# A change to a kernel

A Trainium2 kernel in Tile. Each change is traced through the code before it is run; then its result is given, and at the end why.

## The inputs

From the reference program:

~~~python
D_MODEL = 1024
BATCH = 1
SEQ = 256
DEPTH = 2
N_MIXERS = 4
PLE_DIM = 256
ALPHA = (2 * DEPTH) ** 0.25
BETA = (8 * DEPTH) ** -0.25
LN_EPS = 1e-5
RMS_EPS = 1e-6
FOX_HEADS = 16
FOX_HEAD_DIM = D_MODEL // FOX_HEADS
Q_BLOCK = 128
LRU_WIDTH = 1280
LRU_BLOCKS = 10
LRU_BLOCK_DIM = LRU_WIDTH // LRU_BLOCKS
LRU_CONV = 4
LRU_C = 8.0
CONF_KERNEL = 31
GDN_HEADS = 8
GDN_HEAD_DIM = D_MODEL // GDN_HEADS
GDN_CONV = 4
GDN_CHUNK = 64
D_FF = 2816
N_EXPERTS = 8
TOP_K = 2
D_EXPERT = 3584
MOE_BLOCK = 256
N_FOX = len(range(0, DEPTH, N_MIXERS))
N_LRU = len(range(1, DEPTH, N_MIXERS))
N_CONV = len(range(2, DEPTH, N_MIXERS))
N_GDN = len(range(3, DEPTH, N_MIXERS))
N_DENSE = len(range(0, DEPTH, 2))
N_MOE = len(range(1, DEPTH, 2))
kernel_name = "hybrid_fox_rglru_conformer_gdn_moe_trunk"
~~~

The reference program's inputs, by name, type and shape:

~~~text
x: float32 [1, 256, 1024]
p: float32 [2, 1, 256, 256]
ln_mix_g: float32 [2, 1024]
ln_mix_b: float32 [2, 1024]
ln_ffn_g: float32 [2, 1024]
ln_ffn_b: float32 [2, 1024]
ple_w: float32 [2, 256, 1024]
ple_gate_w: float32 [2, 1024, 1024]
fox_w_in: float32 [1, 1024, 3088]
fox_b_f: float32 [1, 16]
fox_w_out: float32 [1, 1024, 1024]
lru_w_in: float32 [1, 1024, 2560]
lru_conv_w: float32 [1, 4, 1280]
lru_conv_b: float32 [1, 1280]
lru_w_a: float32 [1, 10, 128, 128]
lru_b_a: float32 [1, 1280]
lru_w_x: float32 [1, 10, 128, 128]
lru_b_x: float32 [1, 1280]
lru_lambda: float32 [1, 1280]
lru_w_out: float32 [1, 1280, 1024]
cv_w_in: float32 [0, 1024, 2048]
cv_b_in: float32 [0, 2048]
cv_dw_w: float32 [0, 31, 1024]
cv_dw_b: float32 [0, 1024]
cv_ln_g: float32 [0, 1024]
cv_ln_b: float32 [0, 1024]
cv_w_out: float32 [0, 1024, 1024]
cv_b_out: float32 [0, 1024]
gdn_w_in: float32 [0, 1024, 4112]
gdn_conv_w: float32 [0, 4, 3072]
gdn_a_log: float32 [0, 8]
gdn_dt_bias: float32 [0, 8]
gdn_norm_g: float32 [0, 128]
gdn_w_out: float32 [0, 1024, 1024]
ffn_w_gu: float32 [1, 1024, 5632]
ffn_w_down: float32 [1, 2816, 1024]
moe_w_router: float32 [1, 1024, 8]
moe_b_router: float32 [1, 8]
moe_w_gu: float32 [1, 8, 1024, 7168]
moe_w_down: float32 [1, 8, 3584, 1024]
~~~

## The kernel

This version passes the check below. Parts that the changes do not touch are left out, as marked.

~~~python
from contextlib import ExitStack
import concourse.bass as bass
import concourse.tile as tile
from concourse import mybir
from concourse._compat import with_exitstack
F32 = mybir.dt.float32
F32R = mybir.dt.float32r
BF16 = mybir.dt.bfloat16
I32 = mybir.dt.int32
U32 = mybir.dt.uint32
AF = mybir.ActivationFunctionType
ALU = mybir.AluOpType
AX = mybir.AxisListType
PSUM = bass.MemoryType.PSUM
P = 128
S = 256
NT = S // P
D = 1024
KD = D // P
ALPHA = 4 ** 0.25
LN_EPS = 1e-5
HEADS = 16
# ... lines 23 to 25 left out
LRU_W = 1280
LRU_B = LRU_W // P
N_EXP = 8
D_EXP = 3584
# ... lines 30 to 38 stand in the diff
    def __init__(self, nc, pool):
# ... lines 40 to 45 stand in the diff
        i = len(self.raws)
        src, _, loads = self.todo[i]
        if self.pool2 is not None and i % (N_RAW + N_RAW2) >= N_RAW:
            raw = self.pool2.tile(list(src.shape), F32, tag="raw2", name=f"raw{i}", bufs=N_RAW2)
        else:
            raw = self.pool.tile(list(src.shape), F32, tag="raw", name=f"raw{i}", bufs=N_RAW)
# ... lines 52 to 54 left out
        self.raws.append(raw)
    def _split_one(self):
        nc, n = self.nc, len(self.parts)
        i, q = divmod(n, 2)
        raw, (src, lo_engine, _) = self.raws[i], self.todo[i]
        half = src.shape[1] // 2
        shape = [P, half, src.shape[2]]
        hi = self.pool.tile(shape, F32R, tag="whi", name=f"whi{n}", bufs=N_PIECE)
        lo = self.pool.tile(shape, F32R, tag="wlo", name=f"wlo{n}", bufs=N_PIECE)
        piece = raw[:, q * half:(q + 1) * half, :]
        nc.scalar.copy(hi, piece)
        lo_engine.tensor_sub(lo, piece, hi.bitcast(F32))
        self.parts.append((hi, lo))
        if q:
            self.raws[i] = None
# ... lines 70 to 78 stand in the diff
        i = 2 * self.used
        halves = self.parts[i], self.parts[i + 1]
        self.parts[i] = self.parts[i + 1] = None
        half = self.todo[self.used][0].shape[1] // 2
        self.used += 1
        def w(k):
            hi, lo = halves[k // half]
            return hi[:, k % half, :], lo[:, k % half, :]
        return w
@with_exitstack
def hybrid_trunk_kernel(ctx: ExitStack, tc: tile.TileContext, x, p, ln_mix_g, ln_mix_b, ln_ffn_g, ln_ffn_b,
                        ple_w, ple_gate_w, fox_w_in, fox_b_f, fox_w_out, lru_w_in, lru_conv_w, lru_conv_b,
                        lru_w_a, lru_b_a, lru_w_x, lru_b_x, lru_lambda, lru_w_out, ffn_w_gu, ffn_w_down,
                        moe_w_router, moe_b_router, moe_w_gu, moe_w_down, out):
    nc = tc.nc
    V, A, T, G = nc.vector, nc.scalar, nc.tensor, nc.gpsimd
    consts = ctx.enter_context(tc.tile_pool(name="consts", bufs=1))
    keep = ctx.enter_context(tc.tile_pool(name="keep", bufs=1))
    wpool = ctx.enter_context(tc.tile_pool(name="wpool", bufs=1))
    ps = ctx.enter_context(tc.tile_pool(name="ps", bufs=1, space=PSUM))
    dense = ExitStack()
    act = dense.enter_context(tc.tile_pool(name="act", bufs=1))
    uid = [0]
    def nm(s):
        uid[0] += 1
        return f"{s}_{uid[0]}"
    def bank(tag):
        return ps.tile([P, 512], F32, tag=tag, name=nm(tag), bufs={"acc": 4, "mm": 2, "tr": 2}[tag])
    def slab(shape, dt=F32):
        return act.tile(shape, dt, tag="slab", name=nm("slab"), bufs=N_SLAB)
    def x_tile():
        return keep.tile([P, D], F32, tag="x", name=nm("x"), bufs=4)
    HALF = [slice(0, 512), slice(512, 1024)]
    TOK = [slice(0, P), slice(P, 2 * P)]
    ws = Stream(nc, wpool)
# ... lines 114 to 117 left out
    def moe_cols(e, up, j, h):
        c = up * D_EXP + 512 * j
        return moe_w_gu[0, e][512 * h:512 * (h + 1), c:c + 512].rearrange("(k p) n -> p k n", p=P)
    def add_ple(i, lo=None):
        ws.add(rows(ple_w[i], 0), lo)
# ... lines 123 to 125 left out
    for g in range(2):
        for part in range(3):
            for c in range(2):
                ws.add(cols(fox_w_in[0], part * D + g * 512 + c * 256), loads=1 if g + part + c else 2)
    for c in range(4):
        ws.add(rows(fox_w_out[0], 256 * c))
    add_ple(0, G)
    NJ = D_FF // 256
    for j in range(NJ):
        ws.add(cols(ffn_w_gu[0], 256 * j), None if j else G)
        ws.add(cols(ffn_w_gu[0], D_FF + 256 * j))
        if 0 < j < NJ - 1:
            ws.add(rows(ffn_w_down[0], 256 * (j - 1)))
    for j in (NJ - 2, NJ - 1):
        ws.add(rows(ffn_w_down[0], 256 * j))
    add_gate(0)
    for j in range(5):
        ws.add(cols(lru_w_in[0], LRU_W + 256 * j))
    for j in range(5):
        ws.add(cols(lru_w_in[0], 256 * j))
    for j in range(5):
        ws.add(rows(lru_w_out[0], 256 * j))
    LAST = N_EXP * NG
    def new_pair(s):
        return 0 < s < LAST and s % (2 * NG) == 0
    def add_gu(s, up):
        if s < LAST:
            ws.add(moe_cols(s // NG, up, s % NG, 0), None if s + up else G)
            ws.add(moe_cols(s // NG, up, s % NG, 1), None if s + up else G)
    def add_down(s):
        if s:
# ... lines 157 to 162 stand in the diff
            add_down(s)
        else:
# ... lines 165 to 172 stand in the diff
        t = x_tile()
# ... lines 174 to 180 stand in the diff
    G.iota(diff_i, pattern=[[1, P]], base=0, channel_multiplier=-1)
    ident = consts.tile([P, P], F32, name="ident")
    V.tensor_scalar(ident, diff_i, 0.0, None, op0=ALU.is_equal)
    ident_r = consts.tile([P, P], F32R, name="ident_r")
    V.tensor_scalar(ident_r, diff_i, 0.0, None, op0=ALU.is_equal)
    ident_b = consts.tile([P, P], BF16, name="ident_b")
    V.tensor_scalar(ident_b, diff_i, 0.0, None, op0=ALU.is_equal)
    triu_ones = consts.tile([P, 2 * P], F32, name="triu_ones")
    V.memset(triu_ones, 1.0)
    V.tensor_scalar(triu_ones[:, 0:P], diff_i, 0.0, None, op0=ALU.is_ge)
    before = consts.tile([P, P], BF16, name="before")
    V.tensor_scalar(before, diff_i, 0.0, None, op0=ALU.is_gt)
    ones_b = consts.tile([P, P], BF16, name="ones_b")
    V.memset(ones_b, 1.0)
    maskc = consts.tile([P, P], BF16, name="maskc")
    V.tensor_scalar(maskc, diff_i, 0.0, NEG, op0=ALU.is_gt, op1=ALU.mult)
    slot_i = consts.tile([P, P], I32, name="slot_i")
    G.iota(slot_i, pattern=[[1, P]], base=0, channel_multiplier=0)
    slots = consts.tile([P, P], F32, name="slots")
# ... lines 200 to 218 stand in the diff
        T.matmul(o, ll, rh, start=False, stop=last)
    def tok_cols(o, xT, w, tb, k0=0, nk=KD, first=True, last=True):
        for k in range(nk):
# ... lines 222 to 237 stand in the diff
                        first and q == 0 and k == 0, last and q == n_p - 1 and k == 1)
    ln_gb = {}
    def load_ln(key, g, b):
        ts = []
        for v in (g, b):
            t = keep.tile([P, D], F32, tag="lngb", name=nm("lngb"), bufs=2)
            nc.sync.dma_start(t, v.rearrange("(o d) -> o d", o=1).broadcast_to([P, D]))
            ts.append(t)
        ln_gb[key] = ts
    def norm_stats(t, n, st):
        V.bn_stats(st[:, n, :], t[:, HALF[n]])
    def norm_apply(t, st, key):
        g, b = ln_gb[key]
        mv = keep.tile([P, 2], F32, tag="lnmv", name=nm("lnmv"), bufs=2)
# ... lines 252 to 262 stand in the diff
        t, st = x_tile(), new_stats()
# ... lines 264 to 271 stand in the diff
            t = keep.tile([P, PLE], F32, tag="praw", name=nm("praw"), bufs=2)
            nc.sync.dma_start(t, p[i, 0, TOK[tb], :])
            ts.append(t)
        return ts
    def p_transpose(ts):
        b = bank("tr")
        for tb in range(NT):
            for k in range(2):
                T.transpose(b[:, k * S + tb * P:k * S + (tb + 1) * P], ts[tb][:, k * P:(k + 1) * P], ident)
        hi = keep.tile([P, 2, S], F32R, tag="pTh", name=nm("pTh"), bufs=1)
        lo = keep.tile([P, 2, S], F32R, tag="pTl", name=nm("pTl"), bufs=1)
        bv = b.rearrange("p (k t) -> p k t", k=2)
        A.copy(hi, bv)
        V.tensor_sub(lo, bv, hi.bitcast(F32))
        return hi, lo
    def ple_proj(pT, new):
        ph, pl = pT
        w = ws.take()
        r = []
        for tb in range(NT):
            t = new()
            for n in range(2):
                b = bank("mm")
                for k in range(2):
                    hi, lo = w(k)
                    mm3(b, ph[:, k, TOK[tb]], pl[:, k, TOK[tb]], hi[:, HALF[n]], lo[:, HALF[n]], k == 0, k == 1)
# ... lines 298 to 311 stand in the diff
                done(tb, n)
    def log1p_exp_neg(z, shape, name):
        def t_(s):
            return consts.tile(shape, F32, name=f"{name}_{s}")
        e, d, q, q2, s = t_("e"), t_("d"), t_("q"), t_("q2"), t_("s")
        V.scalar_tensor_tensor(e, z, -1.0, z, op0=ALU.mult, op1=ALU.min)
        A.activation(e, e, AF.Exp)
# ... lines 319 to 323 left out
        for c in (11, 9, 7, 5, 3, 1):
            V.tensor_mul(s, s, q2)
            V.tensor_scalar_add(s, s, 2.0 / c)
        V.tensor_mul(s, s, q)
# ... lines 328 to 334 stand in the diff
    V.tensor_sub(wf_l, wf_raw, wf_h.bitcast(F32))
    fps = bank("tr")
    for k in range(KD):
        xh, xl = xT[k // 4]
        mm3(fps[:HEADS, 0:S], wf_h[:, k, :], wf_l[:, k, :], xh[:, k % 4, :], xl[:, k % 4, :], k == 0, k == KD - 1)
    fzT = consts.tile([HEADS, S], F32, name="fzT")
    V.tensor_scalar(fzT, fps[:HEADS, 0:S], bf, None, op0=ALU.add)
    fz_ps = bank("tr")
    fzv = fz_ps[:, 0:NT * HEADS].rearrange("p (t h) -> p t h", t=NT)
    for tb in range(NT):
        T.transpose(fzv[:, tb, :], fzT[:, TOK[tb]], ident[:HEADS, :HEADS])
    fz = consts.tile([P, NT, HEADS], F32, name="fz")
    V.tensor_copy(fz, fzv)
    l1 = log1p_exp_neg(fz, [P, NT, HEADS], "lf")
    logf = consts.tile([P, NT, HEADS], F32, name="logf")
    V.scalar_tensor_tensor(logf, fz, 0.0, l1, op0=ALU.min, op1=ALU.subtract)
    cb = bank("tr")
    T.matmul(cb[:HEADS, 0:S], logf[:, 0, :], triu_ones, start=True, stop=False)
    T.matmul(cb[:HEADS, P:S], logf[:, 1, :], triu_ones[:, 0:P], start=False, stop=True)
    cT = consts.tile([HEADS, S], F32, name="cT")
    ncT = consts.tile([HEADS, S], F32, name="ncT")
    V.tensor_copy(cT, cb[:HEADS, 0:S])
    A.mul(ncT, cb[:HEADS, 0:S], -1.0)
    att = ExitStack()
    ap = att.enter_context(tc.tile_pool(name="att", bufs=1))
    def in_proj(g):
        qk = {"q": [], "k": []}
        for which, crow, src in (("q", 64, cT), ("k", 65, ncT)):
            for c in range(2):
                t = slab([P, 4, S])
                G.memset(t[64:128, :, :], 0.0)
                G.memset(t[64:66, :, :], 1.0)
                h0 = g * 8 + c * 4
                nc.sync.dma_start(t[crow:crow + 1, :, :], src[h0:h0 + 4, :])
                w = ws.take()
                tv = t.rearrange("p (t two) s -> p t two s", two=2)
                b = bank("mm")
                bv = b.rearrange("p (t s) -> p t s", t=2)
                for u in range(2):
                    feat_cols(bv[:, u, :], xT, w, u)
                for two in range(2):
                    src_ps = bv[two * 64:(two + 1) * 64, :, :]
                    if which == "q":
                        A.mul(tv[0:64, :, two, :], src_ps, DH ** -0.5)
                    else:
                        V.tensor_copy(tv[0:64, :, two, :], src_ps)
                qk[which].append(t)
        vt = slab([P, NT, 512])
        w0, w1 = ws.take(), ws.take()
        for tb in range(NT):
            b = bank("mm")
# ... lines 386 to 389 left out
    def attend(g, qs, ks, vt, oT):
        for tb in range(NT):
            nk = tb + 1
# ... lines 393 to 397 left out
            for h0 in range(0, 8, hp):
                if h0 % 4 == 0:
                    obs.append(bank("acc"))
                b = bank("mm")
                bv = b.rearrange("p (h s) -> p h s", h=hp)
                for h in range(hp):
                    hh = h0 + h
                    T.matmul(bv[:, h, :], qs[hh // 4][:, hh % 4, TOK[tb]], ks[hh // 4][:, hh % 4, 0:kw],
                             start=True, stop=False)
                    T.matmul(bv[:, h, kw - P:], ident_b, maskc, start=False, stop=True)
                V.tensor_reduce(nmx[:, h0:h0 + hp], bv, axis=AX.X, op=ALU.max, negate=True)
                pr = ap.tile([P, hp, kw], F32, tag="pr", name=nm("pr"), bufs=3)
                for h in range(hp):
                    A.activation(pr[:, h, :], bv[:, h, :], AF.Exp, bias=nmx[:, h0 + h:h0 + h + 1],
                                 accum_out=ssum[:, h0 + h:h0 + h + 1])
                pb = bank("tr")
                pv = pb.rearrange("p (h k q) -> p h k q", h=hp, k=nk)
                for h in range(hp):
                    for k in range(nk):
                        T.transpose(pv[:, h, k, :], pr[:, h, k * P:(k + 1) * P], ident)
                prT = ap.tile([P, hp, nk, P], F32, tag="prT", name=nm("prT"), bufs=3)
                V.tensor_copy(prT, pv)
                for h in range(hp):
                    hh = h0 + h
                    pair = (hh // 2) * P
                    for k in range(nk):
                        T.matmul(obs[-1][:, (hh % 4) * P:(hh % 4 + 1) * P], prT[:, h, k, :], vt[:, k, pair:pair + P],
                                 start=k == 0, stop=k == nk - 1)
            rs = ap.tile([P, 8], F32, tag="rs", name=nm("rs"), bufs=2)
            V.reciprocal(rs, ssum)
            o = ap.tile([P, 512], F32, tag="o", name=nm("o"), bufs=2)
            ov = o.rearrange("p (q two d) -> p q two d", two=2, d=DH)
            rv = rs.rearrange("p (q two) -> p q two", two=2)
            for q, ob in enumerate(obs):
                obv = ob.rearrange("p (a two d) -> p a two d", two=2, d=DH)
                for two in range(2):
                    src = obv.rearrange("p (q w) two d -> p q w two d", w=2)[:, :, two, two, :]
                    V.tensor_mul(ov[:, 2 * q:2 * q + 2, two, :], src,
# ... lines 436 to 439 left out
    p0 = p_load(0)
    load_ln("mix0", ln_mix_g[0], ln_mix_b[0])
    pT = p_transpose(p0)
# ... lines 443 to 445 left out
    att.close()
    def half_parts(yT, c, w):
        hi, lo = yT[c // 2]
        k = 2 * (c % 2)
        return hi[:, k:k + 2, :], lo[:, k:k + 2, :], w
    def accumulators():
        return [[bank("acc") for _ in range(2)] for _ in range(NT)]
    accs = accumulators()
    for c in range(2):
# ... lines 455 to 468 stand in the diff
    chan = consts.tile([80, P], F32, name="chan")
    nc.sync.dma_start(chan[0:40, :], lru_conv_w[0].rearrange("k (c p) -> (k c) p", p=P))
    for n, v in enumerate((lru_conv_b, lru_b_a, lru_b_x, lru_lambda)):
        nc.sync.dma_start(chan[40 + 10 * n:50 + 10 * n, :], v[0].rearrange("(c p) -> c p", p=P))
    wr_raw = consts.tile([P, KD, N_EXP], F32, name="wr_raw")
    nc.sync.dma_start(wr_raw, moe_w_router[0].rearrange("(k p) n -> p k n", p=P))
    br_b = consts.tile([P, N_EXP], F32, name="br_b")
    nc.sync.dma_start(br_b, moe_b_router.broadcast_to([P, N_EXP]))
    wax = []
    for c in range(0, LRU_B, 4):
        n = min(4, LRU_B - c)
        t = slab([P, 2, 4, P])
        for k, w in enumerate((lru_w_a, lru_w_x)):
            nc.sync.dma_start(t[:, k, 0:n, :], w[0][c:c + n].rearrange("n i j -> i n j"))
        wax.append(t)
    ff = ExitStack()
    fp = ff.enter_context(tc.tile_pool(name="ff", bufs=1))
    accs = accumulators()
    def ff_up(j):
        wg, wu = ws.take(), ws.take()
        hh = fp.tile([P, 2, S], F32R, tag="hh", name=nm("hh"), bufs=3)
        hl = fp.tile([P, 2, S], F32R, tag="hl", name=nm("hl"), bufs=3)
        for c in range(2):
            b = bank("mm")
            feat_cols(b[:, 0:S], xT, wg, c)
            feat_cols(b[:, S:2 * S], xT, wu, c)
            sl = fp.tile([P, S], F32, tag="sl", name=nm("sl"), bufs=3)
            A.activation(sl, b[:, 0:S], AF.Silu)
            V.tensor_mul(sl, sl, b[:, S:2 * S])
            A.copy(hh[:, c, :], sl)
            V.tensor_sub(hl[:, c, :], sl, hh[:, c, :].bitcast(F32))
        return hh, hl
    held = ff_up(0)
    for j in range(1, NJ):
        h_new = ff_up(j)
        if j < NJ - 1:
            part = (*held, ws.take())
            for tb in range(NT):
                row_chunks(accs[tb], [part], tb, j == 1, False)
            held = h_new
    parts = [(*held, ws.take()), (*h_new, ws.take())]
    xT = new_xT()
# ... lines 511 to 517 stand in the diff
    b = bank("tr")
    T.transpose(b[:, 0:80], chan, ident[0:80, 0:80])
    ch = consts.tile([P, 80], F32, name="ch")
    V.tensor_copy(ch, b[:, 0:80])
# ... lines 522 to 528 stand in the diff
    V.tensor_add(sp8, sp8, l1)
    V.tensor_scalar_mul(sp8, sp8, -8.0)
    lru = ExitStack()
    lp = lru.enter_context(tc.tile_pool(name="lru", bufs=1))
    GRP = [range(0, 4), range(4, 8), range(8, 10)]
    def blocks():
        t = [slab([P, 4, S]) for _ in range(3)]
# ... lines 536 to 540 left out
    def gates(c):
        b = bank("tr")
        T.matmul(b[:, 0:S], wax[c // 4][:, 0, c % 4, :], us[c], start=True, stop=True)
        T.matmul(b[:, S:2 * S], wax[c // 4][:, 1, c % 4, :], us[c], start=True, stop=True)
        A.activation(rs_[c], b[:, 0:S], AF.Sigmoid, bias=ch[:, 50 + c:51 + c])
        sig.append(A.activation(is_[c], b[:, S:2 * S], AF.Sigmoid, bias=ch[:, 60 + c:61 + c]))
        G.tensor_mul(is_[c], is_[c], us[c])
# ... lines 548 to 579 stand in the diff
                    u, m = ut[q][:, 0:n, :], rt[q][:, 0:n, :]
# ... lines 581 to 587 stand in the diff
                    n = len(grp)
                    m = rt[q][:, 0:n, :]
                    sq_i = A.activation(m, m, AF.Sqrt)
                    V.tensor_mul(it[q][:, 0:n, :], it[q][:, 0:n, :], m)
# ... lines 592 to 601 stand in the diff
            A.activation(ge, gv, AF.Gelu_apprx_tanh)
        for t in range(2):
# ... lines 604 to 615 stand in the diff
    self32 = persist([P, NT, N_EXP], F32, "self32")
    wt = persist([P, NT, N_EXP], F32, "wt")
    posm = persist([P, NT, N_EXP], F32, "posm")
# ... lines 619 to 625 stand in the diff
                T.transpose(b[:, k * P:(k + 1) * P], x3[tb][:, h * 512 + k * P:h * 512 + (k + 1) * P], ident)
            (V.tensor_copy if h else A.copy)(x3T[:, 4 * h:4 * h + 4, :], b.rearrange("p (k t) -> p k t", k=4))
        def small(s, w=N_EXP, dt=F32):
            return consts.tile([P, w], dt, tag=s, name=nm(s), bufs=2)
        lgT_ps = bank("tr")
        for k in range(KD):
            T.matmul(lgT_ps[0:N_EXP, 0:P], wr_raw[:, k, :], x3T[:, k, :], start=k == 0, stop=k == KD - 1)
        lgT = consts.tile([N_EXP, P], F32, tag="lgT", name=nm("lgT"), bufs=2)
        V.tensor_copy(lgT, lgT_ps[0:N_EXP, 0:P])
        lg_ps = bank("tr")
        T.transpose(lg_ps[:, 0:N_EXP], lgT, ident[0:N_EXP, 0:N_EXP])
# ... lines 637 to 648 left out
        if tb:
            T.matmul(o, ones_b, sel[:, 0, :], start=True, stop=False)
        T.matmul(o, before, sel[:, tb, :], start=tb == 0, stop=True)
        V.scalar_tensor_tensor(posm[:, tb, :], o, 1.0, self32[:, tb, :], op0=ALU.add, op1=ALU.mult)
        V.tensor_scalar_add(posm[:, tb, :], posm[:, tb, :], -1.0)
        def weights():
            w1, w2 = small("w1", 1), small("w2", 1)
            V.tensor_sub(w2, mx[:, 1:2], mx[:, 0:1])
            A.activation(w2, w2, AF.Exp)
            V.tensor_scalar_add(w1, w2, 1.0)
            V.reciprocal(w1, w1)
            V.tensor_mul(w2, w2, w1)
            V.tensor_scalar_mul(s1, s1, w1)
            V.scalar_tensor_tensor(wt[:, tb, :], s2, w2, s1, op0=ALU.mult, op1=ALU.add)
        return weights
    pos_ps = bank("mm")
# ... lines 665 to 676 stand in the diff
        A.copy(x3h[tb], x3[tb])
        (V if tb else G).tensor_sub(x3l[tb], x3[tb], x3h[tb].bitcast(F32))
    def gather(e0):
        oh = []
        for tb in range(NT):
            t = mp.tile([P, 2 * CAP], F32R, tag=f"oh{tb}", name=nm("oh"), bufs=1)
            for e in range(2):
                V.tensor_scalar(t[:, e * CAP:(e + 1) * CAP], slots, posm[:, tb, e0 + e:e0 + e + 1], None,
                                op0=ALU.is_equal)
            oh.append(t)
        xe = [(mp.tile([P, 4, S], F32R, tag="xe", name=nm("xe"), bufs=4),
               mp.tile([P, 4, S], F32R, tag="xe", name=nm("xe"), bufs=4)) for _ in range(2)]
        for d in range(KD):
            b = bank(("tr", "mm")[d % 2])
            for part, src in enumerate((x3h, x3l)):
                for tb in range(NT):
                    T.matmul(b[:, part * S:(part + 1) * S], src[tb][:, d * P:(d + 1) * P], oh[tb],
                             start=tb == 0, stop=tb == NT - 1)
            A.copy(xe[d // 4][0][:, d % 4, :], b[:, 0:S])
            V.tensor_copy(xe[d // 4][1][:, d % 4, :], b[:, S:2 * S])
        ohT = []
        for e in range(2):
            b = bank("tr")
            br = b.bitcast(F32R)
            for tb in range(NT):
                T.transpose(br[:, TOK[tb]], oh[tb][:, e * CAP:(e + 1) * CAP], ident_r)
            t = mp.tile([P, S], F32R, tag="ohT", name=nm("ohT"), bufs=4)
            A.copy(t, b[:, 0:S])
            ohT.append(t)
        return xe, ohT
    def moe_gu_half(o, xe, col, k0):
        tok_cols(o, xe, ws.take(), col, k0, 4, k0 == 0, k0 == 4)
    def moe_h_transpose(h):
        b = bank("tr")
        for k in range(4):
            T.transpose(b[:, k * P:(k + 1) * P], h[:, k * P:(k + 1) * P], ident)
        hT = mp.tile([P, 4, P], F32R, tag="hT", name=nm("hT"), bufs=1)
        hTl = mp.tile([P, 4, P], F32R, tag="hTl", name=nm("hTl"), bufs=1)
        bv = b.rearrange("p (k t) -> p k t", k=4)
        A.copy(hT, bv)
        V.tensor_sub(hTl, bv, hT.bitcast(F32))
        return hT, hTl
    def moe_down(y, hT, hTl, j):
        ch_ = [ws.take()]
        for c in range(2):
            for n in range(2):
                for k in range(2):
                    hi, lo = ch_[c](k)
                    mm3(y[n], hT[:, 2 * c + k, :], hTl[:, 2 * c + k, :], hi[:, HALF[n]], lo[:, HALF[n]],
                        j == 0 and c == 0 and k == 0, j == NG - 1 and c == 1 and k == 1)
# ... lines 727 to 748 stand in the diff
            V.tensor_scalar_add(pz, posm[:, tb, e:e + 1], -float(CAP))
            t = lt.tile([P, CAP], F32R, tag=f"oh{tb}", name=nm("oh"), bufs=1)
            V.tensor_scalar(t, slots, pz, None, op0=ALU.is_equal)
            oh.append(t)
        for d in range(KD):
            b = bank("mm")
            for n, src in enumerate((x3h, x3l)):
                for tb in range(NT):
                    T.matmul(b[:, 0:CAP], src[tb][:, d * P:(d + 1) * P], oh[tb],
                             start=n == 0 and tb == 0, stop=n == 1 and tb == NT - 1)
            V.tensor_copy(xe[:, d * CAP:(d + 1) * CAP], b[:, 0:CAP])
        V.memset(y, 0.0)
        for j in range(NG):
            gu = []
            for up in range(2):
# ... lines 764 to 808 stand in the diff
    for tb in range(NT):
        t = x_tile()
        A.mul(t, x3[tb], ALPHA)
        acc.append(t)
    cnt_ps = pos_ps[0:1, 32:32 + N_EXP]
    for tb in range(NT):
        T.matmul(cnt_ps, ones_b[:, 0:1], sel[:, tb, :], start=tb == 0, stop=tb == NT - 1)
    V.tensor_copy(cnt[:, 0:N_EXP], cnt_ps)
    V.tensor_reduce(cnt[:, N_EXP:N_EXP + 1], cnt_ps, axis=AX.X, op=ALU.max)
    h = hT = y = None
    for s in range(LAST + 1):
# ... lines 820 to 824 left out
        if pj == 0:
            y = [bank("acc") for _ in range(2)]
        def down():
            hT = moe_h_transpose(h)
            return hT
        if new_pair(s):
            pairs[e // 2] = gather(e)
            hT = moe_h_transpose(h)
            moe_down(y, *hT, pj)
        if s < LAST:
            xe = pairs[e // 2][0]
            gb = bank("mm")
            moe_gu_half(gb, xe, e % 2, 0)
        if s and not new_pair(s):
            hT = moe_h_transpose(h)
        if s < LAST:
            moe_gu_half(gb, xe, e % 2, 4)
            sl = mp.tile([P, 512], F32, tag="sl", name=nm("sl"), bufs=2)
            A.activation(sl, gb, AF.Silu)
# ... lines 844 to 850 stand in the diff
            moe_gu_half(ub, xe, e % 2, 4)
# ... lines 852 to 860 stand in the diff
        st = new_stats()
        for n in range(2):
            norm_stats(acc[tb], n, st)
        norm_apply(acc[tb], st, "ffn1")
# ... lines 865 to 871 stand in the diff
        "lru_lambda", "lru_w_out", "ffn_w_gu", "ffn_w_down", "moe_w_router", "moe_b_router", "moe_w_gu",
        "moe_w_down"]
_OUTS = [((1, S, D), "float32")]
def kernel(**inputs):
# ... lines 876 to 882 left out
    for name in _INS:
        a = _np.ascontiguousarray(inputs[name])
        arrays[f"in_{name}_dram"] = a
        args.append(nc.dram_tensor(f"in_{name}_dram", a.shape, _mybir.dt.from_np(a.dtype), kind="ExternalInput").ap())
    for i, (shape, dtype) in enumerate(_OUTS):
        dt = _mybir.dt.from_np(_np.dtype(dtype))
        args.append(nc.dram_tensor(f"out_{i}_dram", shape, dt, kind="ExternalOutput").ap())
# ... lines 890 to 894 left out
~~~

## The check

Each version is built for the chip and then run in the instruction-level simulator with its race detector on. The run must end, and the outputs must be finite and agree with the reference within bounds. A version can fail by a data race, a semaphore race, a deadlock, NaN or inf, wrong values, a read of memory that it has not written, or a refusal by the build. The simulator fills memory that was never written with NaN and refuses most reads of bytes that still belong to an earlier tile. Tile gives a tile its slot at its first write; tiles of one tag take their slots in the order in which the code first writes them, while other ready work may be reordered; a deadlock over slots is found when the kernel is built.

## Change 1, to the kernel above

~~~diff
--- before.py
+++ after.py
@@ -30,9 +30,9 @@
 NG = D_EXP // 512
 CAP = 128
 NEG = -1.0e30
-N_RAW = 4
-N_RAW2 = 2
-N_PIECE = 6
+N_RAW = 5
+N_RAW2 = 4
+N_PIECE = 5
 N_SLAB = 16
 LATE_STEP = (N_EXP - 2) * NG + 4
 class Stream:
@@ -40,6 +40,7 @@
         self.nc, self.pool, self.pool2 = nc, pool, None
         self.todo, self.raws, self.parts = [], [], []
         self.used = 0
+        self.limit = None
     def add(self, src, lo=None, loads=1):
         self.todo.append((src, lo or self.nc.vector, loads))
     def _load_one(self):
@@ -70,9 +71,12 @@
     def ahead(self):
         n = len(self.todo)
         ring = N_RAW + (N_RAW2 if self.pool2 is not None else 0)
-        while len(self.raws) < min(n, self.used + N_PIECE // 2 + ring):
+        while len(self.raws) < min(n, self.used + (N_PIECE + 1) // 2 + ring):
             self._load_one()
-        while len(self.parts) < min(2 * n, 2 * self.used + N_PIECE):
+        upto = min(2 * n, 2 * self.used + max(N_PIECE, 2))
+        if self.limit is not None:
+            upto = min(upto, max(self.limit, 2 * self.used + 2))
+        while len(self.parts) < upto:
             self._split_one()
     def take(self):
         self.ahead()
@@ -157,6 +161,7 @@
             e, j = divmod(s - 1, NG)
             ws.add(rows(moe_w_down[0, e], 512 * j))
             ws.add(rows(moe_w_down[0, e], 512 * j + 256))
+    add_ple(1, G)
     for s in range(LAST + 1):
         if not new_pair(s):
             add_gu(s, 0)
@@ -165,8 +170,6 @@
             add_down(s)
             add_gu(s, 0)
         add_gu(s, 1)
-        if s == LAST - 3:
-            add_ple(1)
     add_gate(1)
     xcur = []
     for tb in range(NT):
@@ -174,7 +177,7 @@
         nc.sync.dma_start(t, x[0, TOK[tb], :])
         xcur.append(t)
     wf_raw = consts.tile([P, KD, HEADS], F32, name="wf_raw")
-    A.dma_start(wf_raw, fox_w_in[0][:, 3 * D:].rearrange("(k p) n -> p k n", p=P))
+    nc.sync.dma_start(wf_raw, fox_w_in[0][:, 3 * D:].rearrange("(k p) n -> p k n", p=P))
     bf = consts.tile([HEADS, 1], F32, name="bf")
     A.dma_start(bf, fox_b_f.rearrange("o h -> h o"))
     diff_i = consts.tile([P, P], I32, name="diff_i")
@@ -200,19 +203,26 @@
     V.tensor_copy(slots, slot_i)
     nhalf = consts.tile([P, 1], F32, name="nhalf")
     G.memset(nhalf, -0.5)
+    def splits_after(*ins):
+        with ExitStack() as st:
+            for i in ins:
+                st.enter_context(tc.issue_after(i.ins))
+            ws.limit = None
+            ws.ahead()
     def transposed(get, tb, dst):
         b = bank("tr")
         for k in range(4):
             T.transpose(b[:, k * P:(k + 1) * P], get(k), ident)
         bv = b.rearrange("p (k t) -> p k t", k=4)
         hi, lo = dst
-        A.copy(hi[:, :, TOK[tb]], bv)
-        V.tensor_sub(lo[:, :, TOK[tb]], bv, hi[:, :, TOK[tb]].bitcast(F32))
+        return (A.copy(hi[:, :, TOK[tb]], bv),
+                V.tensor_sub(lo[:, :, TOK[tb]], bv, hi[:, :, TOK[tb]].bitcast(F32)))
     def new_xT():
         return [(slab([P, 4, S], F32R), slab([P, 4, S], F32R)) for _ in range(2)]
     def x_transpose(xt, tb, dst, half=None):
         for h in range(2) if half is None else (half,):
-            transposed(lambda k: xt[:, h * 512 + k * P:h * 512 + (k + 1) * P], tb, dst[h])
+            ins = transposed(lambda k: xt[:, h * 512 + k * P:h * 512 + (k + 1) * P], tb, dst[h])
+        return ins
     def mm3(o, lh, ll, rh, rl, first, last):
         T.matmul(o, lh, rh, start=first, stop=False)
         T.matmul(o, lh, rl, start=False, stop=False)
@@ -222,16 +232,17 @@
             xh, xl = xT[(k0 + k) // 4]
             kk = (k0 + k) % 4
             mm3(o, xh[:, kk, TOK[tb]], xl[:, kk, TOK[tb]], *w(k), first and k == 0, last and k == nk - 1)
-    def feat_cols(o, xT, w, c):
+    def feat_cols(o, xT, w, c, k0=0, nk=KD, first=True, last=True):
         sl = slice(c * P, (c + 1) * P)
-        for k in range(KD):
+        for k in range(k0, k0 + nk):
             xh, xl = xT[k // 4]
             hi, lo = w(k)
-            mm3(o, hi[:, sl], lo[:, sl], xh[:, k % 4, :], xl[:, k % 4, :], k == 0, k == KD - 1)
+            mm3(o, hi[:, sl], lo[:, sl], xh[:, k % 4, :], xl[:, k % 4, :],
+                first and k == k0, last and k == k0 + nk - 1)
     def row_chunks(accs, parts, tb, first, last):
         n_p = len(parts)
-        for n in range(2):
-            for q, (yh, yl, w) in enumerate(parts):
+        for q, (yh, yl, w) in enumerate(parts):
+            for n in range(2):
                 for k in range(2):
                     hi, lo = w(k)
                     mm3(accs[n], yh[:, k, TOK[tb]], yl[:, k, TOK[tb]], hi[:, HALF[n]], lo[:, HALF[n]],
@@ -252,11 +263,12 @@
         V.bn_aggr(mv, st)
         rstd = keep.tile([P, 1], F32, tag="lnrs", name=nm("lnrs"), bufs=2)
         G.tensor_scalar_add(rstd, mv[:, 1:2], LN_EPS)
-        G.tensor_tensor(rstd, rstd, nhalf, op=ALU.pow)
+        ins = G.tensor_tensor(rstd, rstd, nhalf, op=ALU.pow)
         for ns in HALF:
             V.scalar_tensor_tensor(t[:, ns], t[:, ns], mv[:, 0:1], g[:, ns], op0=ALU.subtract, op1=ALU.mult)
         for ns in HALF:
             V.scalar_tensor_tensor(t[:, ns], t[:, ns], rstd, b[:, ns], op0=ALU.mult, op1=ALU.add)
+        return ins
     def new_stats():
         return keep.tile([P, 2, 6], F32, tag="lnst", name=nm("lnst"), bufs=2)
     def residual_norm(accs, xt, key):
@@ -264,8 +276,7 @@
         for n in range(2):
             V.scalar_tensor_tensor(t[:, HALF[n]], xt[:, HALF[n]], ALPHA, accs[n], op0=ALU.mult, op1=ALU.add)
             norm_stats(t, n, st)
-        norm_apply(t, st, key)
-        return t
+        return t, norm_apply(t, st, key)
     def p_load(i):
         ts = []
         for tb in range(NT):
@@ -298,14 +309,14 @@
                 A.copy(t[:, HALF[n]], b)
             r.append(t)
         return r
-    def ple_gate(xs, xT, ple, done):
+    def ple_gate(xs, xT, ple, new_sg, done):
         for n in range(2):
             w0, w1 = ws.take(), ws.take()
             for tb in range(NT):
                 b = bank("mm")
                 tok_cols(b[:, 0:256], xT, w0, tb)
                 tok_cols(b[:, 256:512], xT, w1, tb)
-                sg = keep.tile([P, 512], F32, tag="sg", name=nm("sg"), bufs=2)
+                sg = new_sg()
                 A.activation(sg, b, AF.Sigmoid)
                 V.tensor_mul(sg, sg, ple[tb][:, HALF[n]])
                 V.tensor_add(xs[tb][:, HALF[n]], xs[tb][:, HALF[n]], sg)
@@ -328,7 +339,8 @@
         return s
     xT = new_xT()
     for tb in range(NT):
-        x_transpose(xcur[tb], tb, xT)
+        ins = x_transpose(xcur[tb], tb, xT)
+    splits_after(*ins)
     wf_h = consts.tile([P, KD, HEADS], F32R, name="wf_h")
     wf_l = consts.tile([P, KD, HEADS], F32R, name="wf_l")
     A.copy(wf_h, wf_raw)
@@ -455,14 +467,17 @@
         part = half_parts(oT, c, ws.take())
         for tb in range(NT):
             row_chunks(accs[tb], [part], tb, c == 0, False)
+    ws.limit = 2 * ws.used + 5
     parts = [half_parts(oT, c, ws.take()) for c in (2, 3)]
     xT = new_xT()
     x1 = []
     for tb in range(NT):
         row_chunks(accs[tb], parts, tb, False, True)
-        x1.append(residual_norm(accs[tb], xcur[tb], "mix0"))
+        t, ins = residual_norm(accs[tb], xcur[tb], "mix0")
+        x1.append(t)
         if tb == 0:
             x_transpose(x1[0], 0, xT)
+    splits_after(ins)
     ple = ple_proj(pT, lambda: slab([P, D]))
     x_transpose(x1[1], 1, xT)
     load_ln("ffn0", ln_ffn_g[0], ln_ffn_b[0])
@@ -511,7 +526,8 @@
     x2 = []
     for tb in range(NT):
         row_chunks(accs[tb], parts, tb, False, True)
-        x2.append(residual_norm(accs[tb], x1[tb], "ffn0"))
+        t, ins = residual_norm(accs[tb], x1[tb], "ffn0")
+        x2.append(t)
         x_transpose(x2[tb], tb, xT)
     ff.close()
     load_ln("mix1", ln_mix_g[1], ln_mix_b[1])
@@ -522,7 +538,7 @@
     lam = ch[:, 70:80]
     sp8 = consts.tile([P, LRU_B], F32, name="sp8")
     xT3 = new_xT()
-    ple_gate(x2, xT, ple, lambda tb, n: x_transpose(x2[tb], tb, xT3, n))
+    ple_gate(x2, xT, ple, lambda: slab([P, 512]), lambda tb, n: x_transpose(x2[tb], tb, xT3, n))
     xT = xT3
     l1 = log1p_exp_neg(lam, [P, LRU_B], "sp")
     V.tensor_scalar(sp8, lam, -1.0, 0.0, op0=ALU.mult, op1=ALU.max)
@@ -548,32 +564,36 @@
         V.tensor_scalar_mul(rs_[c], rs_[c], sp8[:, c:c + 1])
     for j in range(5):
         w = ws.take()
-        b = bank("mm")
-        bv = b.rearrange("p (t s) -> p t s", t=2)
-        for t in range(2):
-            feat_cols(bv[:, t, :], xT, w, t)
+        if j == 0:
+            bv = [bank("acc")[:, 0:S] for _ in range(2)]
+            for k0 in (0, 4):
+                for t in range(2):
+                    feat_cols(bv[t], xT, w, t, k0, 4, k0 == 0, k0 == 4)
+        else:
+            b = bank("mm")
+            bv = [b[:, 0:S], b[:, S:2 * S]]
+            for t in range(2):
+                feat_cols(bv[t], xT, w, t)
         for t in range(2):
             c = 2 * j + t
             u = us[c]
-            A.activation(u, bv[:, t, :], AF.Identity, bias=ch[:, 40 + c:41 + c], scale=ch[:, 30 + c:31 + c])
+            A.activation(u, bv[t], AF.Identity, bias=ch[:, 40 + c:41 + c], scale=ch[:, 30 + c:31 + c])
             for k in range(3):
                 sh = 3 - k
-                V.scalar_tensor_tensor(u[:, sh:], bv[:, t, 0:S - sh], ch[:, 10 * k + c:10 * k + c + 1], u[:, sh:],
+                V.scalar_tensor_tensor(u[:, sh:], bv[t][:, 0:S - sh], ch[:, 10 * k + c:10 * k + c + 1], u[:, sh:],
                                        op0=ALU.mult, op1=ALU.add)
-        if j > 1:
-            gates(2 * j - 4)
-            gates(2 * j - 3)
+        for c in {2: (0, 1), 3: (2, 3), 4: (4, 5, 6, 7)}.get(j, ()):
+            gates(c)
     gate_ps = []
-    for j, tag in enumerate(("mm", "mm", "tr", "tr", "mm")):
+    for j, tag in enumerate(("mm", "mm", "tr", "tr", "acc")):
         w = ws.take()
         b = bank(tag)
         for t in range(2):
             feat_cols(b[:, t * S:(t + 1) * S], xT, w, t)
         gate_ps.append(b)
-        if j < 2:
-            gates(2 * j + 6)
-            gates(2 * j + 7)
-        if j == 1:
+        if j == 0:
+            gates(8)
+            gates(9)
             with tc.issue_after(sig[-1].ins):
                 for q, grp in enumerate(GRP):
                     n = len(grp)
@@ -581,7 +601,7 @@
                     A.activation(u, m, AF.Exp)
                     sq = slab([P, 4, S])
                     th = A.activation(sq[:, 0:n, :], m, AF.Tanh, scale=-1.0)
-                    A.activation(m, u, AF.Square)
+                    G.tensor_mul(m, u, u)
                     V.scalar_tensor_tensor(m, m, 1.0, sq[:, 0:n, :], op0=ALU.add, op1=ALU.mult)
             with tc.issue_after(th.ins):
                 for q, grp in enumerate(GRP):
@@ -592,10 +612,11 @@
                     for c in grp:
                         V.tensor_tensor_scan(rs_[c], us[c], is_[c], 0.0, op0=ALU.mult, op1=ALU.add)
     accs = accumulators()
+    pT = p_transpose(p_load(1))
     parts = []
     for j in range(5):
-        yh = lp.tile([P, 2, S], F32R, tag="yh", name=nm("yh"), bufs=2)
-        yl = lp.tile([P, 2, S], F32R, tag="yl", name=nm("yl"), bufs=2)
+        yh = keep.tile([P, 2, S], F32R, tag="yh", name=nm("yh"), bufs=2)
+        yl = keep.tile([P, 2, S], F32R, tag="yl", name=nm("yl"), bufs=2)
         ge = lp.tile([P, 2, S], F32, tag="ge", name=nm("ge"), bufs=2)
         gv = gate_ps[j].rearrange("p (t s) -> p t s", t=2)
         with tc.issue_after(sq_i.ins):
@@ -604,12 +625,18 @@
             V.tensor_mul(ge[:, t, :], ge[:, t, :], rs_[2 * j + t])
         A.copy(yh, ge)
         V.tensor_sub(yl, ge, yh.bitcast(F32))
+        if j == 3:
+            ws.limit = 2 * ws.used + 5
         parts.append((yh, yl, ws.take()))
         if j < 3:
             for tb in range(NT):
                 row_chunks(accs[tb], parts, tb, j == 0, False)
             parts = []
     lru.close()
+    dense.close()
+    moe = ExitStack()
+    mp = moe.enter_context(tc.tile_pool(name="moe", bufs=1))
+    ws.pool2 = mp
     def persist(shape, dt, name):
         return consts.tile(shape, dt, name=name)
     sel = persist([P, NT, N_EXP], BF16, "sel")
@@ -619,7 +646,7 @@
     cnt = persist([1, N_EXP + 1], I32, "cnt")
     x3, acc = [], []
     def route(tb):
-        x3T = keep.tile([P, KD, P], F32, tag="x", name=nm("x3T"), bufs=4)
+        x3T = keep.tile([P, KD, P], F32, tag=("x", "lngb")[tb], name=nm("x3T"), bufs=(4, 2)[tb])
         for h in range(2):
             b = bank("tr")
             for k in range(4):
@@ -665,12 +692,12 @@
     wts = []
     for tb in range(NT):
         row_chunks(accs[tb], parts, tb, False, True)
-        x3.append(residual_norm(accs[tb], x2[tb], "mix1"))
+        t, ins = residual_norm(accs[tb], x2[tb], "mix1")
+        x3.append(t)
+        if tb:
+            splits_after(ins)
+            ple = ple_proj(pT, x_tile)
         wts.append(route(tb))
-    dense.close()
-    moe = ExitStack()
-    mp = moe.enter_context(tc.tile_pool(name="moe", bufs=1))
-    ws.pool2 = mp
     x3h = [mp.tile([P, D], F32R, name=f"x3h{tb}") for tb in range(NT)]
     x3l = [mp.tile([P, D], F32R, name=f"x3l{tb}") for tb in range(NT)]
     for tb in range(NT):
@@ -727,22 +754,24 @@
             if c == 0:
                 ch_.append(ws.take())
     def moe_split(y):
-        yh = mp.tile([P, D], F32R, tag="yh", name=nm("yh"), bufs=1)
-        yl = mp.tile([P, D], F32R, tag="yl", name=nm("yl"), bufs=1)
+        r = []
         for n in range(2):
-            A.copy(yh[:, HALF[n]], y[n])
-            V.tensor_sub(yl[:, HALF[n]], y[n], yh[:, HALF[n]].bitcast(F32))
-        return yh, yl
-    def moe_combine(e, ohT, yh, yl):
+            yh = keep.tile([P, 512], F32R, tag="yh", name=nm("yh"), bufs=2)
+            yl = keep.tile([P, 512], F32R, tag="yl", name=nm("yl"), bufs=2)
+            A.copy(yh, y[n])
+            V.tensor_sub(yl, y[n], yh.bitcast(F32))
+            r.append((yh, yl))
+        return r
+    def moe_combine(e, ohT, ys):
         for tb in range(NT):
-            for n in range(2):
+            for n, (yh, yl) in enumerate(ys):
                 b = bank("acc")
-                T.matmul(b, ohT[:, TOK[tb]], yl[:, HALF[n]], start=True, stop=False)
-                T.matmul(b, ohT[:, TOK[tb]], yh[:, HALF[n]], start=False, stop=True)
+                T.matmul(b, ohT[:, TOK[tb]], yl, start=True, stop=False)
+                T.matmul(b, ohT[:, TOK[tb]], yh, start=False, stop=True)
                 V.scalar_tensor_tensor(acc[tb][:, HALF[n]], b, wt[:, tb, e:e + 1], acc[tb][:, HALF[n]],
                                        op0=ALU.mult, op1=ALU.add)
     def late_expert(lt, big, e):
-        xe, y, w0, w1 = big
+        xe, y, w0, w1, h, hT = big
         oh = []
         for tb in range(NT):
             pz = lt.tile([P, 1], F32, tag="pz", name=nm("pz"), bufs=2)
@@ -764,45 +793,42 @@
                 b = bank("mm")
                 for k in range(KD):
                     w = (w0, w1)[k % 2]
-                    nc.sync.dma_start(w[:, HALF[0]], moe_cols(e, up, j, k // 4)[:, k % 4, :])
-                    T.matmul(b, xe[:, k * CAP:(k + 1) * CAP], w[:, HALF[0]], start=k == 0, stop=k == KD - 1)
+                    nc.sync.dma_start(w, moe_cols(e, up, j, k // 4)[:, k % 4, :])
+                    T.matmul(b, xe[:, k * CAP:(k + 1) * CAP], w, start=k == 0, stop=k == KD - 1)
                 gu.append(b)
-            h = lt.tile([P, 512], F32, tag="sl", name=nm("sl"), bufs=1)
             A.activation(h, gu[0], AF.Silu)
             V.tensor_mul(h, h, gu[1])
             b = bank("mm")
             for k in range(4):
                 T.transpose(b[:, k * P:(k + 1) * P], h[:, k * P:(k + 1) * P], ident)
-            hT = lt.tile([P, 4, P], F32, tag="hT", name=nm("hT"), bufs=1)
-            V.tensor_copy(hT, b.rearrange("p (k t) -> p k t", k=4))
+            V.tensor_copy(hT, b)
             for k in range(4):
-                w = (w0, w1)[k % 2]
-                nc.sync.dma_start(w, moe_w_down[0, e][(4 * j + k) * P:(4 * j + k + 1) * P, :])
-                for n in range(2):
+                for n, w in enumerate((w0, w1)):
+                    nc.sync.dma_start(w, moe_w_down[0, e][(4 * j + k) * P:(4 * j + k + 1) * P, HALF[n]])
                     b = bank("mm")
-                    T.matmul(b, hT[:, k, :], w[:, HALF[n]], start=True, stop=True)
+                    T.matmul(b, hT[:, k * P:(k + 1) * P], w, start=True, stop=True)
                     V.tensor_add(y[:, HALF[n]], y[:, HALF[n]], b)
         for tb in range(NT):
             b = bank("mm")
             T.transpose(b[:, 0:P], oh[tb].bitcast(F32), ident)
-            ohT = lt.tile([P, 4, P], F32, tag="hT", name=nm("ohT"), bufs=1)
-            V.tensor_copy(ohT[:, 0, :], b[:, 0:P])
+            V.tensor_copy(hT[:, 0:P], b[:, 0:P])
             for n in range(2):
                 b = bank("mm")
-                T.matmul(b, ohT[:, 0, :], y[:, HALF[n]], start=True, stop=True)
+                T.matmul(b, hT[:, 0:P], y[:, HALF[n]], start=True, stop=True)
                 V.scalar_tensor_tensor(acc[tb][:, HALF[n]], b, wt[:, tb, e:e + 1], acc[tb][:, HALF[n]],
                                        op0=ALU.mult, op1=ALU.add)
     def value(c):
         return nc.values_load(cnt[0:1, c:c + 1], min_val=0, max_val=S,
                               skip_runtime_bounds_check_because="an expert gets at most all tokens")
     def late_experts():
-        big = [x_tile(), x_tile()] + [keep.tile([P, D], F32, tag="lngb", name=nm("lngb"), bufs=2) for _ in range(2)]
+        big = [keep.tile([P, D], F32, tag="lngb", name=nm("late"), bufs=2) for _ in range(2)]
+        big += [keep.tile([P, 512], F32, tag=t, name=nm("late"), bufs=2) for t in ("yh", "yl")]
+        big += [mp.tile([P, 512], F32, tag="sl", name=nm("late"), bufs=2), mp.tile([P, 512], F32, tag="hT", name=nm("late"), bufs=1)]
         with tc.tile_pool(name="late", bufs=1) as lt:
             with tc.If(value(N_EXP) > CAP):
                 for e in range(N_EXP):
                     with tc.If(value(e) > CAP):
                         late_expert(lt, big, e)
-    p1 = p_load(1)
     pairs = {0: gather(0)}
     for w in wts:
         w()
@@ -844,7 +870,7 @@
         if s and not new_pair(s):
             moe_down(y, *hT, pj)
         if s and pj == NG - 1:
-            yh, yl = moe_split(y)
+            ys = moe_split(y)
         if s < LAST:
             ub = bank("mm")
             moe_gu_half(ub, xe, e % 2, 0)
@@ -852,9 +878,7 @@
             V.tensor_mul(sl, sl, ub)
             h = sl
         if s and pj == NG - 1:
-            moe_combine(pe, pairs[pe // 2][1][pe % 2], yh, yl)
-        if s == LAST - 3:
-            ple = ple_proj(p_transpose(p1), x_tile)
+            moe_combine(pe, pairs[pe // 2][1][pe % 2], ys)
     xT = [(mp.tile([P, 4, S], F32R, tag="xe", name=nm("xe"), bufs=4),
            mp.tile([P, 4, S], F32R, tag="xe", name=nm("xe"), bufs=4)) for _ in range(2)]
     for tb in range(NT):
@@ -865,7 +889,7 @@
         x_transpose(acc[tb], tb, xT)
     def store(tb, n):
         nc.sync.dma_start(out[0, TOK[tb], HALF[n]], acc[tb][:, HALF[n]])
-    ple_gate(acc, xT, ple, store)
+    ple_gate(acc, xT, ple, lambda: mp.tile([P, 512], F32, tag="sl", name=nm("sg"), bufs=2), store)
     moe.close()
 _INS = ["x", "p", "ln_mix_g", "ln_mix_b", "ln_ffn_g", "ln_ffn_b", "ple_w", "ple_gate_w", "fox_w_in", "fox_b_f",
         "fox_w_out", "lru_w_in", "lru_conv_w", "lru_conv_b", "lru_w_a", "lru_b_a", "lru_w_x", "lru_b_x",
~~~

### Trace

1. Hunks in order.
   - Constants: `N_RAW` 4 to 5, `N_RAW2` 2 to 4, `N_PIECE` 6 to 5.
   - `Stream`: new `limit`; `ahead` gets new bounds.
   - `add_ple(1, G)` moves before the MoE weights.
   - `wf_raw` is loaded from the sync queue.
   - `splits_after` is added; `transposed`, `x_transpose`, `norm_apply` and `residual_norm` return instructions.
   - `feat_cols` takes a k range; `row_chunks` swaps its loops.
   - `ple_gate` takes `new_sg`.
   - LRU: j=0 uses two "acc" banks, gates are regrouped, Square goes to Pool, the last gate bank is "acc".
   - `yh`/`yl` move to `keep`, and the `moe` pool opens before routing.
   - `x3T` of tb=1 takes tag "lngb".
   - `ple_proj(pT, x_tile)` moves into the tb=1 trip.
   - `moe_split`/`moe_combine` use per-half tiles.
   - The late expert borrows lngb, yh, yl, sl and hT. The final `sg` uses "sl".

2. Does `N_PIECE = 5` starve a user of two weights? At `used=u` the splits reach index 2u+4. A pair of takes needs 2u to 2u+3, which is four pieces in five slots. The second take traces splits to 2u+6. Those wait for pieces up to 2u+1, whose matmuls need only pieces already split. Two held parts plus one piece is the worst case, so there is no cycle.

3. Raw ring without pool2: loads reach raw u+7, while u+2 is half split. Raws u+2 to u+7 are six on five slots. Raw u+7 waits for split 2u+5, which waits for a piece of take u, and those matmuls do not need raw u+7. This closes as a delay only.

4. Limit: `ws.limit = 2 * ws.used + 5` with used=u gives splits to 2u+5 at the first take. At the second it is min(2u+7, max(2u+5, 2u+4)) = 2u+5. Index 2u+3 is therefore present for the second part. `splits_after` clears the limit. Its Pool anchor is the `pow`, which depends on row chunks whose weights are already split. The first call anchors on the A copy and the V subtract of the transpose, and neither needs a weight. No loop here.

5. Stream order: the take for ple 1 now follows the five `lru_w_out` takes. `add_ple(1, G)` stands after those adds and before the first `add_gu`, so the order matches. The removed take at `LAST - 3` goes with the removed add.

6. PSUM accumulation. For j=0 each t has its own "acc" bank, so the interleaved k0 groups do not clear each other's bits. In `row_chunks`, n=0 and n=1 are separate banks. First is q=0,k=0 and last is q=n_p-1,k=1 for each n. Correct. "acc" has four banks: two go to j=0, one to `gate_ps[4]`, then `accumulators()` needs four. The fourth accumulator waits for the Gelu reader of `gate_ps[4]` at j=4. That Gelu needs no accumulator completion. However, row chunks for tb=1, n=1 at j=0 must wait for it, while yh with bufs=2 makes j=2 wait for j=0's readers. The `ge` ring also has bufs=2.

7. Correcting the weight of that chain: Gelu j=4 writes `ge` slot 0, which j=2 used. `ge` j=2 is released only after the copy into `yh` j=2, and `yh` j=2 needs `yh` j=0 released. `yh` j=0 is read by the tb=1, n=1 matmuls into the fourth accumulator bank, if that bank is the one held by `gate_ps[4]`. Accumulators in order take the two j=0 banks and one unused bank, and the fourth waits for `gate_ps[4]`, released only by the j=4 Gelu. The cycle is: fourth accumulator, Gelu j=4, `ge` j=4 slot, `yh` j=2, `yh` j=0 readers, fourth accumulator. The other three "acc" banks are open accumulators, so nothing else frees one. This is a slot deadlock.

8. Tag "x", bufs=4, in the moved ple. First writes in code order are x3[0] (while x2[0], x2[1] live), x3T of tb=0, x3[1], then the two `ple` tiles from `ple_proj(pT, x_tile)`. After x2 and x3T are released, the four slots hold x3[0], x3[1], ple[0], ple[1]. Next, `t = x_tile()` and `A.mul(t, x3[tb], ALPHA)` need a fifth slot while reading x3[0]. The ple tiles are read only in the final `ple_gate(acc, ...)`, which depends on `acc`. x3[0] cannot be released before this read. A second cycle stands, independent of scheduling.

9. `x3T` in "lngb": both slots hold mix1 g and b, whose last readers are in `norm_apply` of tb=1. The transposes into x3T come after those, so it fits. The line that loads "ffn1" is left out.

10. Late tiles: yh, yl, sl and hT are each 2048 bytes per partition, and the matmuls that read them have all operands F32. The halves `HALF[n]` match [P, 512]. The call line is left out.

11. Operands: `G.tensor_mul(m, u, u)` is SBUF only, legal for Pool. `new_sg` gives [P,512] SBUF. `splits_after` names exist before use.

12. Space, bytes per partition. wpool: 5·8192 + 10·4096 = 81920. keep: 16384 + 8192 + 4096 + 2048 + 8192 + about 256 = 39168. act: 65536. att: about 16576. consts, by the printed lines and an estimate of the omitted ones: about 13500. The sum is about 216700. The Trainium skill's SBUF page puts usable space at roughly 208 KiB, 212992. The MoE phase without the "late" pool sums to 200960 plus consts, about 214500. The parent by the same count is about 212600. The consts lines are partly left out and the usable figure is approximate, so a refusal for space is a real rival, not settled.

13. Weighing: steps 7 and 8 each give a wait over slots that no order resolves. Step 8 rests wholly on printed lines: four "x" slots, two x3, two ple, and `acc` reading x3 while asking for a fifth. The space total may be refused earlier, but it rests on estimates. The forecast is that the build finds a deadlock over slots.

Verdict before the run: it deadlocks (chance of passing: 4 in 100).

### Result

The version was refused by the build.

~~~text
ValueError: Not enough space for pool "att" with 16.1875 kb per partition, max_allocated=0 in MemoryType.SB. There was 12.40625 kb per partition left
  Pool allocated at kernel.py:371
  line 915, in kernel: hybrid_trunk_kernel(tc, *args)
~~~

## Trying a fix

Step 12's space rival struck: "att" needs 16.1875 kb, 12.40625 remain, 3.78125 short. Moving `yh`/`yl` into `keep` adds 8 kb; dropping `sg` returns 4. Removing separate `pTh`/`pTl` recovers 4, for "moe" too. Steps 7 and 8 remain: the Gelu bank returns to "mm"; `acc` reuses `x3`.

~~~diff
--- before.py
+++ after.py
@@ -285,11 +285,11 @@
             ts.append(t)
         return ts
-    def p_transpose(ts):
+    def p_transpose(ts, pool, th, tl, bufs):
         b = bank("tr")
         for tb in range(NT):
             for k in range(2):
                 T.transpose(b[:, k * S + tb * P:k * S + (tb + 1) * P], ts[tb][:, k * P:(k + 1) * P], ident)
-        hi = keep.tile([P, 2, S], F32R, tag="pTh", name=nm("pTh"), bufs=1)
-        lo = keep.tile([P, 2, S], F32R, tag="pTl", name=nm("pTl"), bufs=1)
+        hi = pool.tile([P, 2, S], F32R, tag=th, name=nm("pTh"), bufs=bufs)
+        lo = pool.tile([P, 2, S], F32R, tag=tl, name=nm("pTl"), bufs=bufs)
         bv = b.rearrange("p (k t) -> p k t", k=2)
         A.copy(hi, bv)
@@ -452,5 +452,5 @@
     p0 = p_load(0)
     load_ln("mix0", ln_mix_g[0], ln_mix_b[0])
-    pT = p_transpose(p0)
+    pT = p_transpose(p0, keep, "yh", "yl", 2)
     attend(0, *qkv, oT)
     qkv = in_proj(1)
@@ -586,5 +586,5 @@
             gates(c)
     gate_ps = []
-    for j, tag in enumerate(("mm", "mm", "tr", "tr", "acc")):
+    for j, tag in enumerate(("mm", "mm", "tr", "tr", "mm")):
         w = ws.take()
         b = bank(tag)
@@ -613,5 +613,5 @@
                         V.tensor_tensor_scan(rs_[c], us[c], is_[c], 0.0, op0=ALU.mult, op1=ALU.add)
     accs = accumulators()
-    pT = p_transpose(p_load(1))
+    p1 = p_load(1)
     parts = []
     for j in range(5):
@@ -638,4 +638,5 @@
     mp = moe.enter_context(tc.tile_pool(name="moe", bufs=1))
     ws.pool2 = mp
+    pT = p_transpose(p1, mp, "hT", "hTl", 1)
     def persist(shape, dt, name):
         return consts.tile(shape, dt, name=name)
@@ -834,7 +835,6 @@
         w()
     for tb in range(NT):
-        t = x_tile()
-        A.mul(t, x3[tb], ALPHA)
-        acc.append(t)
+        A.mul(x3[tb], x3[tb], ALPHA)
+        acc.append(x3[tb])
     cnt_ps = pos_ps[0:1, 32:32 + N_EXP]
     for tb in range(NT):
~~~

"att" should have 16.40625 kb, a margin of 0.21875. "moe" plus "late" count about 79.06 kb against 80.41 once `act` closes. The first `pT` dies before the LRU writes `yh`; the second dies before `moe_h_transpose`. Scaling `x3` in place leaves four "x" tiles, and "mm" frees the fourth accumulator. The left-out lines around the late experts and the new five-piece ring remain the main risks. Chance of passing: 72 in 100.

The patched version passed the check.

The pass shows that the patched version fits and that neither the build nor the simulated run met a deadlock; it was not run on a chip. The patch cures the space fault. The "mm" bank and the in-place `x3` scaling answer steps 7 and 8, but no run tested them alone. Given up: the last gate bank in "acc", where "mm" waits for the first Gelu, and the second `p_transpose` ahead of the "moe" pool.

## Why change 1 failed

The deciding rule comes from the message: a pool must fit in what the pools still open leave. `keep` is open in every phase, so its growth counts against each later pool. Before the change the same reckoning left "att" 0.21875 kb to spare, and that slack was all that protected it. In `wpool` the change cancels: one more raw slot against one fewer `whi` and `wlo` slot.

On a chip. The build refuses this version, so no program exists and nothing reaches a chip.

On a chip. The build refuses this version, so no program exists and nothing reaches a chip.

The trace in hindsight. Step 13 foresaw a refusal by the build but named the wrong one. Step 12 had the sum, about 216700 against 212992, and the parent at about 212600. Step 13 still put space second because "it rests on estimates".

The part that mattered needed no estimate. The passing parent had to fit, and the printed lines give exactly 4096 more bytes in `keep` and zero in `wpool`. Only the parent's slack was uncertain: step 12 put it near 400 bytes, and the message implies 224. The overshoot was therefore nearly settled. No order of the two refusals was argued either.

The 2u+5 of step 4 is to be read as a count, as `len(self.parts) < upto` uses it: the last piece then has index 2u+4, and 2u+3 is covered as the step says.

Step 6 says of the last Gelu that it "needs no accumulator completion". That is false through the `ge` and `yh` rings, as step 7 then shows.

The slot cycles of steps 7 ("acc") and 8 (a fifth "x" tile) follow from the printed code on recheck, but no run reported either. The patched version has neither.

To carry over. When a change enlarges a pool that stays open across phases, add up the exact net byte growth of the open pools and of each later pool, and hold it against the passing parent's slack at that later pool. Growth larger than that slack decides the case even where the total rests partly on estimates.
